# A change to a kernel

A Trainium2 kernel in Tile. Each change is traced through the code before it is run; then its result is given, and at the end why.

## The inputs

From the reference program:

~~~python
D_MODEL = 1024
BATCH = 1
SEQ = 1024
DEPTH = 1
GRID_W = 64
CTX_LEN = 256
N_MIXERS = 2
CONV_WIDTH = 3
GLA_HEADS = 4
GLA_DK_TOT = D_MODEL // 2
GLA_DV_TOT = D_MODEL
GLA_DK = GLA_DK_TOT // GLA_HEADS
GLA_DV = GLA_DV_TOT // GLA_HEADS
GLA_GATE_RANK = 16
GLA_TAU = 16.0
GLA_CHUNK = 64
D_FF = -(-8 * D_MODEL // (3 * 256)) * 256
N_ADA = 6
EPS = 1e-6
kernel_name = "hybrid_conv_gla_diffusion_trunk"
_drawn_inputs = setup_inputs
def setup_inputs(seed: int = 0) -> dict:
    key = jax.random.key(seed)
    ks = jax.random.split(key, 24)
    n_conv = (DEPTH + N_MIXERS - 1) // N_MIXERS
    n_gla = DEPTH // N_MIXERS
    nrm = lambda k, shape, s: jax.random.normal(k, shape, jnp.float32) * s
    d = D_MODEL
    return {
        "x": nrm(ks[0], (BATCH, SEQ, d), 1.0),
        "c": nrm(ks[1], (BATCH, d), 1.0),
        "ctx": nrm(ks[2], (BATCH, CTX_LEN, d), 1.0),
        "c_ctx": nrm(ks[3], (d,), 1.0),
        "ada_w": nrm(ks[4], (DEPTH, d, N_ADA * d), 0.5 * d ** -0.5),
        "ada_b": nrm(ks[5], (DEPTH, N_ADA * d), 0.01),
        "norm1_g": 1.0 + nrm(ks[6], (DEPTH, d), 0.02),
        "norm2_g": 1.0 + nrm(ks[7], (DEPTH, d), 0.02),
        "conv_w_in": nrm(ks[8], (n_conv, d, 3 * d), d ** -0.5),
        "conv_w": nrm(ks[9], (n_conv, CONV_WIDTH, d), CONV_WIDTH ** -0.5),
        "conv_w_out": nrm(ks[10], (n_conv, d, d), d ** -0.5),
        "gla_w_in": nrm(ks[11], (n_gla, d, 2 * GLA_DK_TOT + 2 * GLA_DV_TOT), d ** -0.5),
        "gla_b_r": nrm(ks[12], (n_gla, GLA_DV_TOT), 0.01),
        "gla_w_a1": nrm(ks[13], (n_gla, 2, d, GLA_GATE_RANK), d ** -0.5),
        "gla_w_a2": nrm(ks[14], (n_gla, 2, GLA_GATE_RANK, GLA_DK_TOT), GLA_GATE_RANK ** -0.5),
        "gla_b_a": nrm(ks[15], (n_gla, 2, GLA_DK_TOT), 0.01),
        "gla_norm_g": 1.0 + nrm(ks[16], (n_gla, GLA_DV), 0.02),
        "gla_w_out": nrm(ks[17], (n_gla, GLA_DV_TOT, d), GLA_DV_TOT ** -0.5),
        "ffn_w_in": nrm(ks[18], (DEPTH, d, 2 * D_FF), d ** -0.5),
        "ffn_w_out": nrm(ks[19], (DEPTH, D_FF, d), D_FF ** -0.5),
        "final_g": 1.0 + nrm(ks[20], (d,), 0.02),
    }
def setup_inputs(seed=0):
    import zlib
    import numpy as np
    out = dict(_drawn_inputs(seed))
    spreads = {}
    factors = {'ada_b': 3.418, 'norm1_g': 4.455, 'norm2_g': 34.029, 'final_g': 8.688}
    for name, (base, spread) in spreads.items():
        noise = np.random.default_rng([zlib.crc32(name.encode()), seed]).standard_normal(out[name].shape)
        drawn = base * np.exp(spread * noise) if base else spread * noise
        out[name] = __import__('jax').numpy.asarray(drawn.astype(out[name].dtype))
    for name, factor in factors.items():
        out[name] = (out[name] * factor).astype(out[name].dtype)
    return out
~~~

## The kernel

This version passes the check below.

~~~python
import itertools
from contextlib import ExitStack, nullcontext
import concourse.bass as bass
import concourse.tile as tile
from concourse import mybir
from concourse.masks import make_identity
from concourse._compat import with_exitstack
F32 = mybir.dt.float32
F32R = mybir.dt.float32r
AF = mybir.ActivationFunctionType
ALU = mybir.AluOpType
ENG = mybir.EngineType
P = 128
H = 512
GRID_W = 64
EPS = 1e-6
TERMS = ((0, 0), (0, 1), (1, 0))
@with_exitstack
def trunk_kernel(ctx: ExitStack, tc: tile.TileContext, x, c, ada_w, ada_b, norm1_g, norm2_g,
                 conv_w_in, conv_w, conv_w_out, ffn_w_in, ffn_w_out, final_g, out):
    nc = tc.nc
    x, out = x[0], out[0]
    T, D = x.shape
    KD = D // P
    KH = KD // 2
    NT = T // P
    TH = H // P
    FF = ffn_w_out.shape[1]
    NF = FF // P
    FH = NF // 2
    ada_w = ada_w[0]
    conv_w_in, conv_w_out, conv_w = conv_w_in[0], conv_w_out[0], conv_w[0]
    ffn_w_in, ffn_w_out = ffn_w_in[0], ffn_w_out[0]
    cst = ctx.enter_context(tc.tile_pool(name="cst", bufs=1))
    sb = ctx.enter_context(tc.tile_pool(name="sb", bufs=1))
    dram = ctx.enter_context(tc.tile_pool(name="dram", bufs=1, space=bass.MemoryType.DRAM))
    psp = ctx.enter_context(tc.tile_pool(name="psp", bufs=8, space=bass.MemoryType.PSUM))
    def f(ap):
        return ap.bitcast(F32)
    def t_s(name, shape, dt=F32):
        return sb.tile(shape, dt, name=name, tag="s", bufs=32)
    def t_sr(name, shape):
        return t_s(name, shape, F32R)
    def t_wop(name, shape):
        return sb.tile(shape, F32R, name=name, tag="wop", bufs=8)
    def t_wraw(name, shape):
        return sb.tile(shape, F32, name=name, tag="wraw", bufs=5)
    def t4(name, shape=None):
        return sb.tile(shape or [P, D], F32, name=name, tag="t4", bufs=3)
    def t2(name, shape=None):
        return sb.tile(shape or [P, H], F32, name=name, tag="t2", bufs=6)
    def tiny(name):
        return sb.tile([P, 1], F32, name=name, tag="tiny", bufs=8)
    def bank(name):
        return psp.tile([P, H], F32, name=name, tag="ps")
    def sub(o, a, b):
        return nc.vector.tensor_tensor(o, a, b, op=ALU.subtract)
    def add(o, a, b):
        return nc.vector.tensor_tensor(o, a, b, op=ALU.add)
    def mul(o, a, b):
        return nc.vector.tensor_tensor(o, a, b, op=ALU.mult)
    def split(hi, lo, raw):
        nc.scalar.copy(hi, raw)
        sub(lo, raw, f(hi))
    def in_order(*engines):
        return tc.manual_schedule(engines=set(engines))
    ident = cst.tile([P, P], F32, name="ident")
    ones = cst.tile([P, 1], F32, name="ones")
    mhalf = cst.tile([P, 1], F32, name="mhalf")
    def rows_of(name, vectors):
        rows = t2(name)[:, :P]
        nc.vector.memset(rows, 0.0)
        for r, queue, v in vectors:
            v = v.rearrange("o (k p) -> (o k) p", p=P)
            queue.dma_start(rows[r:r + v.shape[0], :], v)
        return rows
    def columns_of(name, n, rows):
        ps = bank(f"{name}_ps")
        nc.tensor.transpose(ps[:, :P], rows, ident)
        cols = cst.tile([P, n], F32, name=name)
        nc.vector.tensor_copy(cols, ps[:, :n])
        return cols
    R_C, R_G1, R_AB, R_G2, R_CW = 0, KD, 2 * KD, 0, KD
    rows1 = rows_of("rows1", ((R_C, nc.scalar, c), (R_AB, nc.scalar, ada_b), (R_G1, nc.gpsimd, norm1_g)))
    make_identity(nc, ident)
    nc.gpsimd.memset(ones, 1.0)
    nc.gpsimd.memset(mhalf, -0.5)
    rows2 = rows_of("rows2", ((R_G2, nc.gpsimd, norm2_g), (R_CW, nc.gpsimd, conv_w)))
    nc.scalar.activation(rows1[:KD, :], rows1[:KD, :], AF.Silu)
    cols = columns_of("cols", 8 * KD, rows1)
    cs, g1c, ab = cols[:, R_C:R_C + KD], cols[:, R_G1:R_G1 + KD], cols[:, R_AB:]
    ab1 = cst.tile([P, 6 * KD], F32, name="ab1")
    nc.vector.tensor_scalar(ab1, ab, 1.0, None, op0=ALU.add)
    aw = ada_w.rearrange("(k p) (j d) -> p k j d", p=P, j=6)
    class Ada:
        def __init__(self, j0, nj, d0, w, tiles, accs=1):
            self.j0, self.d0, self.w = j0, d0, w
            self.name = f"ada{j0}_{d0}"
            self.acc = [t2(f"{self.name}_acc{i}", [P, nj, w]) for i in range(accs)]
            kk = D // (nj * w)
            self.rows = []
            for k0 in range(0, KD, kk):
                raw = next(tiles)(f"{self.name}_w{k0}", [P, kk, nj, w])
                for j in range(nj):
                    self.last_load = nc.sync.dma_start(raw[:, :, j, :], aw[:, k0:k0 + kk, j0 + j, d0:d0 + w]).ins
                self.rows += [raw[:, i] for i in range(kk)]
            self.done = 0
        def sums(self, n=KD):
            for k in range(self.done, min(self.done + n, KD)):
                acc, by = self.acc[k % len(self.acc)], cs[:, k:k + 1]
                if k < len(self.acc):
                    nc.vector.tensor_scalar(acc, self.rows[k], by, None, op0=ALU.mult)
                else:
                    nc.vector.scalar_tensor_tensor(acc, self.rows[k], by, acc, op0=ALU.mult, op1=ALU.add)
                self.done = k + 1
        def total(self):
            self.ps = []
            for i in range(self.w // P):
                ps = bank(f"{self.name}_ps{i}")
                for j in range(2):
                    for n, acc in enumerate(self.acc):
                        nc.tensor.matmul(ps[:, j:j + 1], lhsT=acc[:, j, i * P:(i + 1) * P], rhs=ones,
                                         start=n == 0, stop=n == len(self.acc) - 1)
                self.ps.append(ps)
        def columns(self, i, g, scale, shift):
            ps, k, j0 = self.ps[i], self.d0 // P + i, self.j0
            nc.vector.tensor_scalar(scale[:, k:k + 1], ps[:, 1:2], ab1[:, (j0 + 1) * KD + k:(j0 + 1) * KD + k + 1],
                                    g[:, k:k + 1], op0=ALU.add, op1=ALU.mult)
            nc.vector.tensor_scalar(shift[:, k:k + 1], ps[:, 0:1], ab[:, j0 * KD + k:j0 * KD + k + 1], None, op0=ALU.add)
        def row(self, to):
            ps = bank(f"{self.name}_ps")
            nc.tensor.matmul(ps[0:1, :], lhsT=ones, rhs=self.acc[0][:, 0, :], start=True, stop=True)
            b = t2(f"{self.name}_b")
            nc.gpsimd.dma_start(b[0:1, :], ada_b[0:1, self.j0 * D + self.d0:self.j0 * D + self.d0 + self.w])
            add(b[0:1, :], ps[0:1, :], b[0:1, :])
            nc.gpsimd.dma_start(to[:, self.d0:self.d0 + self.w], b[0:1, :])
    scale1, shift1, scale2, shift2 = [cst.tile([P, KD], F32, name=n) for n in ("scale1", "shift1", "scale2", "shift2")]
    def rstd_of(sums, name):
        ms = tiny(f"{name}_ms")
        nc.gpsimd.tensor_scalar(ms, sums, 1.0 / D, EPS, op0=ALU.mult, op1=ALU.add)
        r = tiny(f"{name}_r")
        nc.gpsimd.tensor_tensor(r, ms, mhalf, op=ALU.pow)
        return r
    QUARTER = {(0, 0): "11", (0, 1): "12", (1, 0): "21", (1, 1): "22"}
    A = {}
    def a_tiles(name, kp):
        A[name, kp] = [t_sr(f"A{name}{s}{kp}", [P, 2, H]) for s in "hl"]
        return A[name, kp]
    def operand(name, kp, raw):
        split(*a_tiles(name, kp), raw)
    xT = [[t_s(f"xT{h}_{kp}", [P, 2, H]) for kp in range(KH)] for h in range(2)]
    class Tokens:
        def __init__(self, t):
            self.t, self.h, self.i, self.ps = t, t // TH, t % TH, {}
            self.x = t_s(f"x{t}", [P, D])
            nc.sync.dma_start(self.x, x[t * P:(t + 1) * P, :])
        def squares(self):
            self.ss = tiny(f"x{self.t}_ss")
            nc.scalar.activation(xT[1][self.i].rearrange("p k t -> p (k t)"), self.x, AF.Square, accum_out=self.ss)
        def rstd(self):
            self.r = rstd_of(self.ss, f"x{self.t}")
        def scale(self):
            if self.h == 0 or self.i > 1:
                nc.vector.tensor_scalar(self.x, self.x, self.r, None, op0=ALU.mult)
            else:
                nc.scalar.mul(self.x, self.x, self.r)
        def transposes(self, g):
            self.ps[g] = bank(f"xT{self.t}_{g}")
            for i in range(4):
                k = 4 * g + i
                nc.tensor.transpose(self.ps[g][:, i * P:(i + 1) * P], self.x[:, k * P:(k + 1) * P], ident)
        def copies(self, g, vector=(False, False)):
            for kp, vector in zip((2 * g, 2 * g + 1), vector):
                o = xT[self.h][kp][:, :, self.i * P:(self.i + 1) * P]
                src = self.ps[g][:, (kp % 2) * 2 * P:(kp % 2 + 1) * 2 * P].rearrange("p (k t) -> p k t", k=2)
                if vector:
                    nc.vector.tensor_copy(o, src)
                else:
                    nc.scalar.copy(o, src)
    def h_of(k, h):
        hi, lo = A[QUARTER[h, k // KH], k % KH // 2]
        return hi[:, k % 2, :], lo[:, k % 2, :]
    def modulate1(k, h):
        o = xT[h][k // 2][:, k % 2, :]
        nc.scalar.activation(o, o, AF.Identity, scale=scale1[:, k:k + 1], bias=shift1[:, k:k + 1])
        nc.scalar.copy(h_of(k, h)[0], o)
    def low1(k, h):
        hi, lo = h_of(k, h)
        sub(lo, xT[h][k // 2][:, k % 2, :], f(hi))
    C0 = 2
    JS = (2, 1, 0)
    for h in range(1):
        for kp in range(2):
            a_tiles("11", kp), a_tiles("12", kp)
    w0, w0raw, ps0 = [None] * KD, [None] * KD, {}
    def load0(k):
        w0raw[k] = t_wraw(f"w0r_{k}", [P, 3, C0 * P])
        nc.sync.dma_start(w0raw[k], conv_w_in[k * P:(k + 1) * P, :].rearrange("p (j n) -> p j n", j=3)[:, :, :C0 * P])
    def high0(k):
        w0[k] = [(t_sr if k % 2 else t_wop)(f"w0{s}_{k}", [P, 3, C0 * P]) for s in "hl"]
        nc.scalar.copy(w0[k][0], w0raw[k])
    def low0(k):
        sub(w0[k][1], w0raw[k], f(w0[k][0]))
    def term0(k, h, cts=range(C0)):
        for ct in cts:
            for j in JS:
                if k == 0:
                    ps0[ct, j, h] = bank(f"u{ct}_{j}_{h}")
                for i, (wi, hi) in enumerate(TERMS):
                    mm = nc.tensor.matmul(ps0[ct, j, h], lhsT=w0[k][wi][:, j, ct * P:(ct + 1) * P], rhs=h_of(k, h)[hi],
                                          start=(k == 0 and i == 0), stop=(k == KD - 1 and i == 2))
        return mm.ins
    vd = dram.tile([KD, P, T], F32, name="vd")
    def convolve(ct, u, cv):
        cw = [cwc[:, t * KD + ct:t * KD + ct + 1] for t in range(3)]
        nc.scalar.mul(cv, u, cw[1])
        u3 = u.rearrange("p (r w) -> p r w", w=GRID_W)
        cv3 = cv.rearrange("p (r w) -> p r w", w=GRID_W)
        nc.vector.scalar_tensor_tensor(cv3[:, :, 1:], u3[:, :, :-1], cw[0], cv3[:, :, 1:], op0=ALU.mult, op1=ALU.add)
        nc.vector.scalar_tensor_tensor(cv3[:, :, :-1], u3[:, :, 1:], cw[2], cv3[:, :, :-1], op0=ALU.mult, op1=ALU.add)
    first = {}
    def gated0(ct, h):
        u = first[ct, h] = t2(f"u{ct}_{h}")
        nc.scalar.copy(u, ps0[ct, 2, h])
        mul(u, ps0[ct, 1, h], u)
    def mixed0(ct, h):
        cv = t2(f"cv{ct}_{h}")
        convolve(ct, first[ct, h], cv)
        mul(cv, ps0[ct, 0, h], cv)
        nc.gpsimd.dma_start(vd[ct, :, h * H:(h + 1) * H], cv)
    class Pair:
        PLAN = {"P1": ("X", "11"), "P6": ("X", "S2"), "P7": ("X", "S3"), "P4": ("X", "22"), "P2": ("Y", "12"),
                "P5": ("Z", "S1"), "P3": ("Z", "S4")}
        def __init__(self, name, columns, tile=t_wop):
            self.name, self.w, self.banks, self.raw, self.done = name, {}, {}, [], []
            for j, src in enumerate(columns):
                raw = t_wraw(f"wr_{name}_{j}", [P, KD, P])
                self.last_load = nc.sync.dma_start(raw, src.rearrange("(k p) n -> p k n", p=P)).ins
                self.raw.append(raw)
            self.weight("P1", self.raw[0][:, :KH, :], tile)
            self.weight("P2", self.raw[0][:, KH:, :], tile)
        def weight(self, pname, raw, tile=t_wop):
            w = self.w[pname] = tile(f"B{pname}_{self.name}", [P, 2, KH, P])
            split(w[:, 0], w[:, 1], raw)
        def weights(self, tile=t_wop):
            (b11, b21), (b12, b22) = [(raw[:, :KH, :], raw[:, KH:, :]) for raw in self.raw]
            sub(b11, b12, b11)
            self.weight("P5", b11, tile)
            self.weight("P3", b22)
            sub(b12, b22, b12)
            sub(b22, b22, b11)
            self.weight("P6", b22, tile)
            self.weight("P7", b12, tile)
            sub(b21, b21, b22)
            self.weight("P4", b21, tile)
        def products(self, *names):
            for name in names:
                into, aname = self.PLAN[name]
                first = into not in self.banks
                if first:
                    self.banks[into] = bank(f"{into}_{self.name}")
                ps, w = self.banks[into], self.w[name]
                for kp in range(2):
                    for kk in range(2):
                        for i, (wi, hi) in enumerate(TERMS):
                            mm = nc.tensor.matmul(ps, lhsT=w[:, wi, 2 * kp + kk, :], rhs=A[aname, kp][hi][:, kk, :],
                                                  start=(first and kp == 0 and kk == 0 and i == 0),
                                                  stop=(kp == 1 and kk == 1 and i == 2),
                                                  skip_group_check=not first)
                self.last_mm = mm.ins
                self.done.append(name)
                self.after(name, ps)
        def after(self, name, ps):
            if name == "P1":
                self.e = t4(f"e_{self.name}")
                self.p1, self.u2 = self.e[:, :H], self.e[:, H:]
                nc.scalar.copy(self.p1, ps)
            elif name == "P6":
                nc.scalar.copy(self.u2, ps)
            elif name == "P7":
                self.u3 = t2(f"u3_{self.name}")
                nc.scalar.copy(self.u3, ps)
                if "Z" in self.banks:
                    self.c22(self.banks["Z"], self.u3)
            elif name == "P5" and "P7" in self.done:
                self.c22(ps, self.u3)
            elif name == "P2":
                self.c11(ps, self.p1)
            elif name == "P4":
                self.c21(ps)
            elif name == "P3":
                self.c12(ps, self.u2)
                self.finish()
        def finish(self):
            pass
    def in_turn(pairs, count, between=None):
        prev, pairs = None, itertools.islice(pairs, count)
        for p in itertools.chain(pairs, [None]):
            started = p is not None and "X" in p.banks
            if p is not None:
                if started and "P6" not in p.w:
                    p.weights()
                p.products("P6" if started else "P1")
            if prev is not None:
                prev.products("P4", "P3")
                if between:
                    between(prev)
            if p is not None:
                count -= 1
                if "P6" not in p.w:
                    p.weights()
                for name in ("P2", "P6", "P5", "P7") if count else ("P6", "P2", "P7", "P5"):
                    if name not in p.done:
                        p.products(name)
            prev = p
    class Mix(Pair):
        def __init__(self, ct, j, prev):
            self.ct, self.j, self.prev = ct, j, prev
            self.o = prev.o if prev else {}
            super().__init__(f"m{ct}_{j}", [conv_w_in[:, j * D + (ct + i) * P:j * D + (ct + i + 1) * P] for i in range(2)],
                             t_sr if ct == C0 and j > 0 else t_wop)
        def to(self, i, h):
            if self.j == 2 and i not in self.o:
                self.o[i] = t_s(f"u{self.ct + i}", [P, 2, H])
            return self.o[i][:, h, :]
        def c11(self, ps, p1):
            if self.j == 2:
                add(self.to(0, 0), ps, p1)
            else:
                add(p1, ps, p1)
                mul(self.to(0, 0), self.to(0, 0), p1)
        def c21(self, ps):
            if self.j == 2:
                nc.scalar.copy(self.to(0, 1), ps)
            else:
                mul(self.to(0, 1), ps, self.to(0, 1))
        def c22(self, ps, u3):
            if self.j == 2:
                add(self.to(1, 1), ps, u3)
            else:
                add(u3, ps, u3)
                mul(self.to(1, 1), self.to(1, 1), u3)
        def c12(self, ps, u2):
            if self.j == 2:
                add(self.to(1, 0), ps, u2)
            else:
                add(u2, ps, u2)
                mul(self.to(1, 0), self.to(1, 0), u2)
        def finish(self):
            if self.j == 1:
                for i in range(2):
                    cv = t_s(f"cv{self.ct + i}", [P, 2, H])
                    convolve(self.ct + i, self.o[i].rearrange("p h t -> p (h t)"), cv.rearrange("p h t -> p (h t)"))
                    self.o[i] = cv
            elif self.j == 0:
                for i in range(2):
                    nc.gpsimd.dma_start(vd[self.ct + i].rearrange("p (h t) -> p h t", h=2), self.o[i])
    def operands(raw):
        s1 = [t_wraw(f"S1_{kp}", [P, 2, H]) for kp in range(2)]
        for kp in range(2):
            add(s1[kp], raw[1][kp], raw[1][kp + 2])
            operand("S1", kp, s1[kp])
        yield
        for kp in range(2):
            sub(s1[kp], s1[kp], raw[0][kp])
            operand("S2", kp, s1[kp])
        yield
        for kp in range(2):
            sub(raw[1][kp], raw[0][kp], raw[1][kp])
            operand("S3", kp, raw[1][kp])
        yield
        for kp in range(2):
            sub(raw[0][kp + 2], raw[0][kp + 2], s1[kp])
            operand("S4", kp, raw[0][kp + 2])
        yield
    def mixes():
        for ct in range(C0, KD, 2):
            p = None
            for j in JS:
                p = Mix(ct, j, p)
                yield p
    with in_order(ENG.SP, ENG.DVE, ENG.Activation, ENG.PE):
        xs = [Tokens(t) for t in range(TH)]
        spans = [(0, 1, (t_s, t_s)), (1, 1, (t_s, t_s)), (2, 2, (t4, t4, t4, t_wraw)), (4, 2, (t_s,) * 4),
                 (6, 2, (t4, t4, t4, t_wraw))]
        def piece():
            k, n, tiles = spans.pop(0)
            p = Ada(0, 2, k * P, n * P, iter(tiles), 2)
            p.ks = range(k, k + n)
            for kk in p.ks:
                load0(kk)
            return p
        def columns(p):
            if KD - 1 in p.ks:
                high0(KD - 1)
            for i, k in enumerate(p.ks):
                p.columns(i, g1c, scale1, shift1)
                modulate1(k, 0)
                if KD - 1 not in p.ks:
                    high0(k + 1)
        p, r = piece(), piece()
        for i in range(TH):
            xs[i].squares()
            xs[i].rstd()
        for i in range(TH):
            if i == TH - 1:
                p.sums(3)
            xs[i].scale()
            for g in range(2):
                xs[i].transposes(g)
                if i < TH - 1:
                    xs[i].copies(g)
        p.sums()
        high0(0)
        for g in range(2):
            xs[-1].copies(g)
        low0(0)
        p.total()
        columns(p)
        while r:
            then = piece() if spans else None
            n = KD // len(p.ks)
            for k in p.ks:
                r.sums(n)
                low1(k, 0)
                low0(k + 1)
                if k == p.ks[-1]:
                    r.total()
                term0(k, 0)
            if not then:
                xs = [Tokens(TH + i) for i in range(TH)]
                for i in range(TH):
                    xs[i].squares()
                    xs[i].rstd()
            columns(r)
            p, r = r, then
        for i in range(TH):
            xs[i].scale()
        low0(KD - 1)
        low1(KD - 2, 0)
        low1(KD - 1, 0)
        mix = mixes()
        def transposed(i):
            for g in range(2):
                xs[i].transposes(g)
                xs[i].copies(g, (False, True))
        cols2 = columns_of("cols2", 4 * KD, rows2)
        g2c, cwc = cols2[:, R_G2:R_G2 + KD], cols2[:, R_CW:]
        term0(KD - 2, 0)
        transposed(0), transposed(1)
        two = [next(mix) for _ in range(2)]
        term0(KD - 1, 0)
        gated0(0, 0)
        transposed(2), transposed(3)
        mixed0(0, 0)
        two[0].products("P1")
        gated0(1, 0)
        two[1].products("P1")
        mixed0(1, 0)
        for m in two:
            m.products("P2")
    for kp in range(2):
        a_tiles("21", kp), a_tiles("22", kp)
    for k in range(KD):
        modulate1(k, 1)
        low1(k, 1)
        term0(k, 1)
    ops = operands(xT)
    next(ops)
    for ct in range(C0):
        gated0(ct, 1)
        mixed0(ct, 1)
    for _ in ops:
        pass
    g_rows = [dram.tile([1, D], F32, name=f"g{n}_row") for n in (1, 2)]
    pieces = [(2, 1, 0, H), (2, 1, H, H)] + [(3, 2, d0, 2 * P) for d0 in range(0, D, 2 * P)]
    pending = []
    small = itertools.cycle([t_wraw])
    def finish_piece(p=None):
        a = pending.pop(0)
        with tc.issue_after(p.last_mm) if p else nullcontext():
            if a.j0 == 3:
                a.total()
                for i in range(len(a.ps)):
                    a.columns(i, g2c, scale2, shift2)
            else:
                a.row(g_rows[a.j0 == 5])
    def start_piece(p):
        with tc.issue_after(p.last_load):
            a = Ada(*pieces.pop(0), small)
        a.sums()
        pending.append(a)
    def between_mixes(p):
        if pending and p.j == 2:
            finish_piece(p)
        if pending and p.j == 0:
            finish_piece(p)
        if pieces and p.j != 1:
            start_piece(p)
    in_turn(itertools.chain(two, mix), 9, between_mixes)
    wo = []
    for k in range(KD):
        raw = t_wraw(f"wor_{k}", [P, D])
        nc.sync.dma_start(raw, conv_w_out[k * P:(k + 1) * P, :])
        wo.append([t_sr(f"wo{s}_{k}", [P, D]) for s in "hl"])
        split(*wo[k], raw)
    g1 = t_wraw("g1", [P, D])
    nc.gpsimd.dma_start(g1, g_rows[0].broadcast_to([P, D]))
    x1d = dram.tile([T, D], F32, name="x1d")
    h2 = [[None] * KH, [None] * KH]
    def h2_of(t, xn):
        h, ts = t // TH, slice((t % TH) * P, (t % TH + 1) * P)
        for g in range(2):
            ps2 = bank(f"x1T{t}_{g}")
            for i in range(4):
                k = 4 * g + i
                nc.tensor.transpose(ps2[:, i * P:(i + 1) * P], xn[:, k * P:(k + 1) * P], ident)
            for i in range(4):
                k = 4 * g + i
                if t % TH == 0 and k % 2 == 0:
                    h2[h][k // 2] = t_s(f"h2_{k}_{h}", [P, 2, H])
                o, src = h2[h][k // 2][:, k % 2, ts], ps2[:, i * P:(i + 1) * P]
                if i % 2:
                    nc.scalar.activation(o, src, AF.Identity, scale=scale2[:, k:k + 1], bias=shift2[:, k:k + 1])
                else:
                    nc.vector.tensor_scalar(o, src, scale2[:, k:k + 1], shift2[:, k:k + 1], op0=ALU.mult, op1=ALU.add)
    def v_tile(t, parts):
        hi, lo = [t_wop(f"v{s}_t{t}", [P, KD, P]) for s in "hl"]
        for a, b in parts:
            nc.sync.dma_start(f(lo[:, a:b, :]), vd[a:b, :, t * P:(t + 1) * P].rearrange("k p t -> p k t"))
            split(hi[:, a:b, :], lo[:, a:b, :], f(lo[:, a:b, :]))
        return hi, lo
    ys, vt, xr = {}, {}, {}
    def y_steps(t, ks, at=None, then=None):
        if t not in ys:
            ys[t] = [bank(f"y{t}_{n}") for n in range(2)]
        for k in ks:
            for n in range(2):
                for i, (vi, wi) in enumerate(TERMS):
                    mm = nc.tensor.matmul(ys[t][n], lhsT=vt[t][vi][:, k, :], rhs=wo[k][wi][:, n * H:(n + 1) * H],
                                          start=(k == 0 and i == 0), stop=(k == KD - 1 and i == 2))
            if k == at:
                with tc.issue_after(mm.ins):
                    then()
    def residual(t):
        xt = t4(f"xr{t}")
        nc.sync.dma_start(xt, x[t * P:(t + 1) * P, :])
        x1 = t4(f"x1_{t}")
        last = t == NT - 1
        ss = [tiny(f"x1_{t}_ss{n}") for n in range(1 + last)]
        for n in range(2):
            ns = slice(n * H, (n + 1) * H)
            mul(x1[:, ns], ys[t][n], g1[:, ns])
            add(x1[:, ns], x1[:, ns], xt[:, ns])
            if last:
                nc.scalar.activation(xt[:, ns], x1[:, ns], AF.Square, accum_out=ss[n])
        if last:
            add(ss[0], ss[0], ss[1])
        else:
            nc.scalar.activation(xt, x1, AF.Square, accum_out=ss[0])
        nc.gpsimd.dma_start(x1d[t * P:(t + 1) * P, :], x1)
        r = rstd_of(ss[0], f"x1_{t}")
        if last:
            nc.vector.tensor_scalar(xt[:, :H], x1[:, :H], r, None, op0=ALU.mult)
            nc.scalar.mul(xt[:, H:], x1[:, H:], r)
        else:
            nc.scalar.mul(xt, x1, r)
        xr[t] = xt
    K0 = KD - 2
    for t in range(2):
        vt[t] = v_tile(t, ((0, K0), (K0, KD)))
        y_steps(t, range(K0))
    while pending:
        finish_piece()
    for t in range(2):
        vt[t + 2] = v_tile(t + 2, ((0, KD),))
        y_steps(t, range(K0, KD))
        residual(t)
    for t in range(2, NT):
        if t + 2 < NT:
            vt[t + 2] = v_tile(t + 2, ((0, KD),))
        def then():
            h2_of(t - 1 if t > 2 else 0, xr[t - 1 if t > 2 else 0])
        y_steps(t, range(KD), 6 if t == 3 else 4, then)
        if t == 2:
            h2_of(1, xr[1])
        residual(t)
        if t == TH + 1:
            for kp in range(2):
                operand("11", kp, h2[0][kp])
    for kp in range(2):
        operand("12", kp, h2[0][kp + 2])
    class Gate(Pair):
        def __init__(self, ft):
            self.ft = ft
            super().__init__(f"f{ft}", [ffn_w_in[:, j * FF + ft * P:j * FF + (ft + 1) * P] for j in range(2)])
        def c11(self, ps, p1):
            self.sa = t2(f"sa_{self.ft}")
            add(self.sa, ps, p1)
            nc.scalar.activation(self.sa, self.sa, AF.Silu)
        def c21(self, ps):
            self.sc = t2(f"sc_{self.ft}")
            nc.scalar.activation(self.sc, ps, AF.Silu)
        def c22(self, ps, u3):
            add(u3, ps, u3)
        def c12(self, ps, u2):
            add(u2, ps, u2)
        def finish(self):
            at = self.at = t_s(f"a_{self.ft}", [P, 2, H])
            mul(at[:, 1, :], self.u3, self.sc)
            mul(at[:, 0, :], self.u2, self.sa)
    ad = {n: dram.tile([FH, P, H], F32, name=f"ad_{n}") for n in ("11", "12", "22", "S1", "S2", "S3", "S4")}
    acts = {}
    sums_left = []
    def spill(p):
        i = p.ft % FH
        acts[p.ft] = p.at
        if p.ft < FH:
            nc.gpsimd.dma_start(ad["11"][i], p.at[:, 0, :])
            return
        nc.gpsimd.dma_start(ad["12"][i], p.at[:, 0, :])
        nc.gpsimd.dma_start(ad["22"][i], p.at[:, 1, :])
        if i == FH - 1:
            sums_left.append(i)
        else:
            spill_sums(i)
    def spill_sums(i):
        a, at = acts.pop(i), acts.pop(i + FH)
        sx, sy = t_s(f"asx_{i}", [P, 2, H]), t_s(f"asy_{i}", [P, 2, H])
        add(sx[:, 0, :], a[:, 1, :], at[:, 1, :])
        sub(sx[:, 1, :], sx[:, 0, :], a[:, 0, :])
        sub(sy[:, 0, :], a[:, 0, :], a[:, 1, :])
        sub(sy[:, 1, :], at[:, 0, :], sx[:, 1, :])
        nc.gpsimd.dma_start(ad["S1"][i], sx[:, 0, :])
        nc.gpsimd.dma_start(ad["S2"][i], sx[:, 1, :])
        nc.gpsimd.dma_start(ad["S3"][i], sy[:, 0, :])
        nc.gpsimd.dma_start(ad["S4"][i], sy[:, 1, :])
    order = [ft for i in range(FH) for ft in (i, i + FH)]
    two = [Gate(ft) for ft in order[:2]]
    for p in two:
        p.weights(t_sr)
    three = two + [Gate(order[2])]
    three[2].weights()
    for p in two:
        p.products("P1")
    h2_of(NT - 1, xr[NT - 1])
    three[2].products("P1")
    for p in three:
        p.products("P2")
    ops = operands(h2)
    next(ops)
    for p in three:
        p.products("P5")
    next(ops)
    for p in two:
        p.products("P6")
    next(ops)
    for p in two:
        p.products("P7")
    for kp in range(2):
        operand("22", kp, h2[1][kp + 2])
    for p in two:
        p.products("P4")
    next(ops)
    for p in two:
        p.products("P3")
        spill(p)
    pieces += [(5, 1, 0, H), (5, 1, H, H)]
    def between_gates(p):
        spill(p)
        if pending:
            finish_piece(p)
        elif pieces:
            start_piece(p)
    in_turn(itertools.chain(three[2:], map(Gate, order[3:])), NF - 2, between_gates)
    queued = []
    def load(o, src):
        with tc.issue_after(queued[-1]) if queued else nullcontext():
            queued.append(nc.sync.dma_start(o, src).ins)
    ksteps = [(k, min(2, FH - k)) for k in range(0, FH, 2)]
    wq = {"11": (0, 0), "12": (0, 1), "21": (1, 0), "22": (1, 1)}
    tchain = {}
    def wsource(pname, k, n):
        def part(name, where=t_wraw):
            o = where(f"w3_{pname}_{name}_{k}", [P, 2, H])
            kh, nh = wq[name]
            r0 = (kh * FH + k) * P
            load(o[:, :n], ffn_w_out[r0:r0 + n * P, nh * H:(nh + 1) * H].rearrange("(k p) n -> p k n", p=P))
            return o[:, :n]
        if pname == "P1":
            return part("11")
        if pname == "P2":
            o = part("21")
            sub(tchain[k], o, tchain[k])
            return o
        if pname == "P3":
            return part("22")
        if pname == "P5":
            tchain[k] = part("12", t_s)
            sub(tchain[k], tchain[k], part("11"))
        elif pname == "P6":
            sub(tchain[k], part("22"), tchain[k])
        elif pname == "P7":
            o = part("22")
            sub(o, o, part("12"))
            return o
        return tchain[k]
    top, bot = [None] * TH, [None] * TH
    L, R = slice(0, H), slice(H, D)
    def x1_part(t, name, cols, tile):
        x1 = tile(f"{name}{t}", [P, cols.stop - cols.start])
        load(x1, x1d[t * P:(t + 1) * P, cols])
        return x1
    def residual_part(t, z, to, x1, cols):
        mul(to, z, g2[:, cols])
        add(to, to, x1)
        i = 2 * t + (cols is R)
        nc.scalar.activation(x1, to, AF.Square, accum_out=parts[:, i:i + 1])
    parts = cst.tile([P, 2 * NT], F32, name="parts")
    x1b = [None] * TH
    def top_left(t):
        zl = top[t][:, L]
        residual_part(t, zl, zl, x1_part(t, "x1l", L, t2), L)
        mul(zl, zl, fg[:, L])
    def rstd_sum(t):
        s = tiny(f"z{t}_ss")
        add(s, parts[:, 2 * t:2 * t + 1], parts[:, 2 * t + 1:2 * t + 2])
        return rstd_of(s, f"z{t}")
    def epilogue(pname, t, z):
        if pname == "P1":
            top[t] = t_s(f"top{t}", [P, D])
            nc.scalar.copy(top[t][:, L], z)
        elif pname == "P5":
            bot[t] = t_s(f"bot{t}", [P, D])
            nc.scalar.copy(bot[t][:, R], z)
        elif pname == "P6":
            nc.scalar.copy(top[t][:, R], z)
        elif pname == "P2":
            add(top[t][:, L], z, top[t][:, L])
            add(top[t][:, R], top[t][:, R], bot[t][:, R])
            if t < 2:
                top_left(t)
        elif pname == "P7":
            nc.scalar.copy(bot[t][:, L], z)
            x1 = x1b[t] = x1_part(t + TH, "x1", slice(0, D), t_s)
            zr = bot[t][:, R]
            add(zr, bot[t][:, L], zr)
            residual_part(t + TH, zr, zr, x1[:, R], R)
            mul(zr, zr, fg[:, R])
            if t >= 2:
                top_left(t)
        elif pname == "P3":
            zr = top[t][:, R]
            add(zr, z, zr)
            residual_part(t, zr, zr, x1_part(t, "x1r", R, t2), R)
            r = rstd_sum(t)
            nc.vector.scalar_tensor_tensor(zr, zr, r, fg[:, R], op0=ALU.mult, op1=ALU.mult)
            nc.scalar.mul(top[t][:, L], top[t][:, L], r)
            nc.gpsimd.dma_start(out[t * P:(t + 1) * P, :], top[t])
        else:
            zl, rows = bot[t][:, L], out[(t + TH) * P:(t + TH + 1) * P]
            residual_part(t + TH, z, zl, x1b[t][:, L], L)
            r = rstd_sum(t + TH)
            nc.vector.scalar_tensor_tensor(zl, zl, r, fg[:, L], op0=ALU.mult, op1=ALU.mult)
            nc.scalar.mul(bot[t][:, R], bot[t][:, R], r)
            nc.sync.dma_start(rows[:, L], zl)
            nc.scalar.dma_start(rows[:, R], bot[t][:, R])
    zx = [None] * TH
    done = None
    for pname, aname in (("P1", "11"), ("P5", "S1"), ("P6", "S2"), ("P2", "12"), ("P7", "S3"), ("P3", "S4"), ("P4", "22")):
        into_x = pname in ("P1", "P6", "P7", "P4")
        fresh = pname == "P1" or not into_x
        zs = zx if into_x else [None] * TH
        if fresh:
            zs[:] = [bank(f"z{pname}_{t}") for t in range(TH)]
        ops = []
        final = pname == "P4"
        def weights3(k, n):
            wr = wsource(pname, k, n)
            wt = t_sr if final and k >= 8 else t_wop
            w = [wt(f"w3{s}_{pname}_{k}", [P, 2, H])[:, :n] for s in "hl"]
            nc.scalar.copy(w[0], wr)
            return w, wr
        def tokens3(k, n):
            hi, lo = [t_sr(f"a3{s}_{pname}_{k}", [P, 2, H])[:, :n] for s in "hl"]
            load(f(lo), ad[aname][k:k + n].rearrange("k p t -> p k t"))
            nc.scalar.copy(hi, f(lo))
            return (hi, lo), f(lo)
        def low3(k):
            for (hi, lo), raw in ops[k // 2]:
                sub(lo, raw, f(hi))
        def steps(t, k):
            (a, _), (w, _) = ops[k // 2]
            for i, (ai, wi) in enumerate(TERMS):
                mm = nc.tensor.matmul(zs[t], lhsT=a[ai][:, k % 2, t * P:(t + 1) * P], rhs=w[wi][:, k % 2, :],
                                      start=(fresh and k == 0 and i == 0), stop=(k == FH - 1 and i == 2),
                                      skip_group_check=not fresh)
            return mm.ins
        early = {k: weights3(k, n) for k, n in ksteps[:2]} if pname == "P1" else {}
        group = TH - 1 if final else TH
        for k, n in ksteps:
            ops.append((tokens3(k, n), early.get(k) or weights3(k, n)))
            if k >= 2:
                low3(k - 2)
                while sums_left:
                    spill_sums(sums_left.pop())
                for kk in range(k - 2, k):
                    for t in range(group):
                        steps(t, kk)
                if done and k // 2 - 1 < TH:
                    epilogue(done[0], k // 2 - 1, done[1][k // 2 - 1])
            if pname == "P6" and k == 4:
                g2, fg = t_s("g2", [P, D]), t_s("fg", [P, D])
                load(g2, g_rows[1].broadcast_to([P, D]))
                load(fg, final_g.rearrange("(o d) -> o d", o=1).broadcast_to([P, D]))
        low3(FH - 1)
        for t in range(group):
            mm = steps(t, FH - 1)
        if final:
            for t in range(group):
                epilogue(pname, t, zs[t])
            with tc.issue_after(mm):
                for k in range(FH):
                    steps(TH - 1, k)
            epilogue(pname, TH - 1, zs[TH - 1])
        done = (pname, zs)
_INS = ["x", "c", "ada_w", "ada_b", "norm1_g", "norm2_g", "conv_w_in", "conv_w", "conv_w_out",
        "ffn_w_in", "ffn_w_out", "final_g"]
_OUTS = [((1, 1024, 1024), "float32")]
def kernel(**inputs):
    import numpy as _np
    import concourse.bacc as _bacc
    import concourse.tile as _tile
    from concourse import mybir as _mybir
    from concourse.bass_utils import run_bass_kernel_spmd as _run
    nc = _bacc.Bacc("TRN2", target_bir_lowering=False, num_devices=1)
    arrays, args = {}, []
    for name in _INS:
        a = _np.ascontiguousarray(inputs[name])
        arrays[f"in_{name}_dram"] = a
        args.append(nc.dram_tensor(f"in_{name}_dram", a.shape, _mybir.dt.from_np(a.dtype), kind="ExternalInput").ap())
    for i, (shape, dtype) in enumerate(_OUTS):
        dt = _mybir.dt.from_np(_np.dtype(dtype))
        args.append(nc.dram_tensor(f"out_{i}_dram", shape, dt, kind="ExternalOutput").ap())
    with _tile.TileContext(nc) as tc:
        trunk_kernel(tc, *args)
    r = _run(nc, [arrays], core_ids=[0])
    got = tuple(r.results[0][f"out_{i}_dram"] for i in range(len(_OUTS)))
    return got[0]
~~~

## The check

Each version is built for the chip and then run in the instruction-level simulator with its race detector on. The run must end, and the outputs must be finite and agree with the reference within bounds. A version can fail by a data race, a semaphore race, a deadlock, NaN or inf, wrong values, a read of memory that it has not written, or a refusal by the build. The simulator fills memory that was never written with NaN and refuses most reads of bytes that still belong to an earlier tile. Tile gives a tile its slot at its first write; tiles of one tag take their slots in the order in which the code first writes them, while other ready work may be reordered; a deadlock over slots is found when the kernel is built.

## Change 1, to the kernel above

~~~diff
--- before.py
+++ after.py
@@ -594,6 +594,10 @@
         def __init__(self, ft):
             self.ft = ft
             super().__init__(f"f{ft}", [ffn_w_in[:, j * FF + ft * P:j * FF + (ft + 1) * P] for j in range(2)])
+        def weights(self, tile=t_wop):
+            super().weights(tile)
+            if self.ft == order[-1]:
+                start_output()
         def c11(self, ps, p1):
             self.sa = t2(f"sa_{self.ft}")
             add(self.sa, ps, p1)
@@ -672,7 +676,6 @@
             finish_piece(p)
         elif pieces:
             start_piece(p)
-    in_turn(itertools.chain(three[2:], map(Gate, order[3:])), NF - 2, between_gates)
     queued = []
     def load(o, src):
         with tc.issue_after(queued[-1]) if queued else nullcontext():
@@ -705,6 +708,28 @@
             sub(o, o, part("12"))
             return o
         return tchain[k]
+    PRODUCTS = {"P1": "11", "P5": "S1", "P6": "S2", "P2": "12", "P7": "S3", "P3": "S4", "P4": "22"}
+    def weights3(pname, k, n):
+        wr = wsource(pname, k, n)
+        wt = t_sr if pname == "P4" and k >= 8 else t_wop
+        hi, lo = [wt(f"w3{s}_{pname}_{k}", [P, 2, H])[:, :n] for s in "hl"]
+        nc.scalar.copy(hi, wr)
+        return hi, lo, wr
+    def tokens3(pname, k, n):
+        hi, lo = [t_sr(f"a3{s}_{pname}_{k}", [P, 2, H])[:, :n] for s in "hl"]
+        load(f(lo), ad[PRODUCTS[pname]][k:k + n].rearrange("k p t -> p k t"))
+        nc.scalar.copy(hi, f(lo))
+        return hi, lo, f(lo)
+    def low3(hi, lo, raw):
+        sub(lo, raw, f(hi))
+    early = {}
+    def start_output():
+        for k, n in ksteps[:2]:
+            early[k] = tokens3("P1", k, n), weights3("P1", k, n)
+            if k == 0:
+                for operand3 in early[k]:
+                    low3(*operand3)
+    in_turn(itertools.chain(three[2:], map(Gate, order[3:])), NF - 2, between_gates)
     top, bot = [None] * TH, [None] * TH
     L, R = slice(0, H), slice(H, D)
     def x1_part(t, name, cols, tile):
@@ -767,7 +792,7 @@
             nc.scalar.dma_start(rows[:, R], bot[t][:, R])
     zx = [None] * TH
     done = None
-    for pname, aname in (("P1", "11"), ("P5", "S1"), ("P6", "S2"), ("P2", "12"), ("P7", "S3"), ("P3", "S4"), ("P4", "22")):
+    for pname in PRODUCTS:
         into_x = pname in ("P1", "P6", "P7", "P4")
         fresh = pname == "P1" or not into_x
         zs = zx if into_x else [None] * TH
@@ -775,33 +800,22 @@
             zs[:] = [bank(f"z{pname}_{t}") for t in range(TH)]
         ops = []
         final = pname == "P4"
-        def weights3(k, n):
-            wr = wsource(pname, k, n)
-            wt = t_sr if final and k >= 8 else t_wop
-            w = [wt(f"w3{s}_{pname}_{k}", [P, 2, H])[:, :n] for s in "hl"]
-            nc.scalar.copy(w[0], wr)
-            return w, wr
-        def tokens3(k, n):
-            hi, lo = [t_sr(f"a3{s}_{pname}_{k}", [P, 2, H])[:, :n] for s in "hl"]
-            load(f(lo), ad[aname][k:k + n].rearrange("k p t -> p k t"))
-            nc.scalar.copy(hi, f(lo))
-            return (hi, lo), f(lo)
-        def low3(k):
-            for (hi, lo), raw in ops[k // 2]:
-                sub(lo, raw, f(hi))
+        def low(k):
+            for operand3 in ops[k // 2]:
+                low3(*operand3)
         def steps(t, k):
-            (a, _), (w, _) = ops[k // 2]
+            a, w = ops[k // 2]
             for i, (ai, wi) in enumerate(TERMS):
                 mm = nc.tensor.matmul(zs[t], lhsT=a[ai][:, k % 2, t * P:(t + 1) * P], rhs=w[wi][:, k % 2, :],
                                       start=(fresh and k == 0 and i == 0), stop=(k == FH - 1 and i == 2),
                                       skip_group_check=not fresh)
             return mm.ins
-        early = {k: weights3(k, n) for k, n in ksteps[:2]} if pname == "P1" else {}
         group = TH - 1 if final else TH
         for k, n in ksteps:
-            ops.append((tokens3(k, n), early.get(k) or weights3(k, n)))
-            if k >= 2:
-                low3(k - 2)
+            now = early.pop(k, None)
+            ops.append(now or (tokens3(pname, k, n), weights3(pname, k, n)))
+            if k > 2 or k == 2 and pname != "P1":
+                low(k - 2)
                 while sums_left:
                     spill_sums(sums_left.pop())
                 for kk in range(k - 2, k):
@@ -813,7 +827,7 @@
                 g2, fg = t_s("g2", [P, D]), t_s("fg", [P, D])
                 load(g2, g_rows[1].broadcast_to([P, D]))
                 load(fg, final_g.rearrange("(o d) -> o d", o=1).broadcast_to([P, D]))
-        low3(FH - 1)
+        low(FH - 1)
         for t in range(group):
             mm = steps(t, FH - 1)
         if final:
~~~

### Trace

1. The diff, in order.
 - `Gate.weights` is new. It calls `super().weights(tile)`, then `start_output()` when `self.ft == order[-1]`.
 - The `in_turn` call for the gates moves below `load`, `ksteps`, `tchain`, `wsource` and the new helpers.
 - `PRODUCTS` replaces the tuple list. `weights3`, `tokens3` and `low3` move out of the loop and touch tags `wop`, `s` and `wraw`.
 - `start_output` fills `early` with tokens and weights for k=0 and k=2 of P1, and makes the low parts of k=0.
 - The loop takes `early.pop(k, None)`. Its block condition changes from `k >= 2` to `k > 2 or k == 2 and pname != "P1"`.
 - `steps` unpacks triples, and the last low call is `low(FH - 1)`.

2. Names and order. D_FF is 2816, so NF=22 and FH=11. `order` is 0, 11, 1, 12, ..., 10, 21, and `order[-1]` is 21. The first three gates call `weights` before `start_output` exists, but their `ft` values are 0, 11 and 1, so the test is false. Gate 21 runs inside the moved `in_turn`, when `queued`, `load`, `ksteps`, `tchain`, `early` and `low3` are all bound. `PRODUCTS` holds P1, P5, P6, P2, P7, P3, P4 with 11, S1, S2, 12, S3, S4, 22, the same sequence and pairing as before. The names resolve.

3. Does the early read of `ad["11"]` reach unwritten DRAM? `tokens3("P1", 0, 2)` and `tokens3("P1", 2, 2)` read blocks 0 to 3. `spill` writes `ad["11"][i]` after gates 0, 1, 2 and 3, all traced long before gate 21. These are DRAM tiles, so Tile tracks the write-then-read dependency and adds the semaphore. Closed.

4. Slots of `s`, 32 in all. The gates hold A tiles for 11, 12, 22, S1, S2, S3 and S4: 7 × 2 × 2 = 28. In `in_turn`, gate 21 issues P1, then gate 10 issues P4 and P3 and is spilled, then gate 21's `weights` runs. At that point `a_10` is held, making 29. The token tiles want 4, and 3 slots are free. The last reader of the four A11 tiles is gate 21's P1, already traced, so those four can be released as well. That gives 7 for the 4 token tiles, and one remains for `a_21` even before P6, P2, P7 and P5 free more. No cycle.

5. Slots of `wop`, 8 in all. Gate 21 uses seven: P1, P2, P5, P3, P6, P7, P4. The output weights then write h0, l0 and h2. One slot is the eighth and one comes from gate 21's finished P1. h2 may have to await P6 or P2 of gate 21. Those matmuls read weights already made and A tiles already made. P6 also follows the copy of P1 out of bank X, traced earlier. Neither depends on h2, so the wait ends. `wraw` holds 2 for gate 21 plus at most 2 for k=0 and k=2, out of 5. The l2 tile is first written at `low(2)`, after h4, as it was before.

6. Triples. `tokens3` and `weights3` return `(hi, lo, raw)`. `low3(*operand3)` does `sub(lo, raw, f(hi))`. For tokens, raw is `f(lo)`, an in-place subtract as before. In `steps`, `a[ai]` with `ai` 0 or 1 picks hi or lo. Both VectorE inputs are in SBUF and start at partition 0. The new operands are legal.

7. The loop for P1, by hand, with `ksteps` = (0,2), (2,2), (4,2), (6,2), (8,2), (10,1).
 - k=0: `early` gives the first operands. The condition is false.
 - k=2: `early` gives the second. `k > 2` is false and `pname != "P1"` is false, so the block is skipped.
 - k=4: `low(2)`, then `for kk in range(k - 2, k)` gives kk 2 and 3.
 - k=6, 8, 10: kk 4,5, then 6,7, then 8,9.
 - After the loop: `low(10)` and `steps(t, FH - 1)` with kk 10.

8. Is only `low(k - 2)` skipped at k=2, since k=0's low parts were made by `start_output`? No. The context lines below it, `while sums_left:` and `for kk in range(k - 2, k): for t in range(group): steps(t, kk)`, have the same indentation and belong to the same `if`. So `steps(t, 0)` and `steps(t, 1)` are skipped as well. Does `start_output` issue them? It calls only `tokens3`, `weights3` and `low3`. No other line issues P1 for kk 0 and 1.

9. Consequence in PSUM. P1 is fresh: `zs[:] = [bank(f"zP1_{t}") ...]` names four new tiles. The first matmul into each is now kk=2, i=0, with `start=(fresh and k == 0 and i == 0)` false. `skip_group_check=not fresh` is false, so the group check stays on. The eight banks were used by the gates, whose matmuls covered all 128 partitions and 512 columns. The Trainium skill's PSUM page states that a matmul without `first_mm` accumulates wherever the has-written bit is set, and that matmul writes set the bits while VectorE and ScalarE accesses do not clear them. The new tile's first write therefore adds onto what an earlier gate bank left. That is a read of another tile's data within the accumulate, on every schedule.

10. Remaining places. `sums_left` is now drained at k=4 of P1. S1 is first loaded in P5, so it is written in time, and `a_10` and `a_21` stay held until then. The `done` epilogues do not apply in P1, since `done` is None. For P5 onward k=2 satisfies the condition and all kk 0 to 10 run, with P5, P2 and P3 starting their banks. X products P6, P7 and P4 accumulate on P1's bank and inherit the fault.

11. Weighing. The slot counts, DRAM order and names close. The certain fault is that `zP1_t` never gets its starting matmul and loses kk 0 and 1. If the stale accumulate were let through, the sums would be wrong in every output row. The simulator follows written bits and refuses bytes of an earlier tile, and the group check is on for these matmuls. The accumulate onto another tile's bytes is met before any output comparison. The forecast is a refused stale read at the first P1 matmul of the output product, with wrong values as the second possibility.

Verdict before the run: it reads memory that it has not written, or goes out of bounds (chance of passing: 2 in 100).

### Result

The version read memory that it had not written, or went out of bounds.

~~~text
RuntimeError: Attempt to read data for psum tensor zP1_0_6218 (id: 176) accessed memory that's potentially conflicting with
  - X_f20_5768 (line 55, id: 167)
~~~

## Trying a fix

Steps 8 and 9 found this fault: `zP1_0_6218` (id 176) is accumulated into without a start and meets `X_f20_5768` (id 167), gate 20's X tile. The repair must keep `steps` and `spill_sums` at k=2, skipping only the repeated `low(0)` for P1.

~~~diff
--- before.py
+++ after.py
@@ -815,6 +815,7 @@
             now = early.pop(k, None)
             ops.append(now or (tokens3(pname, k, n), weights3(pname, k, n)))
-            if k > 2 or k == 2 and pname != "P1":
-                low(k - 2)
+            if k >= 2:
+                if k > 2 or pname != "P1":
+                    low(k - 2)
                 while sums_left:
                     spill_sums(sums_left.pop())
~~~

P1 again issues kk 0 to 10, and kk 0 starts each of its four banks, so no stale sum is read. The low parts of k=0 are still made once, in `start_output`. The remaining risk is slots: h0 and l0 of `wop` now stay held until kk 1, but their readers come before h4 and need no later tile. The sums of gates 10 and 21 return to k=2, after both spills. A pass is likely. Chance of passing: 90 in 100.

The patched version passed the check.

The patched version passed; it was not run on a chip. The run confirms that the starting matmul was what was missing and that the slots suffice with h0 and l0 held until kk 1. The patch cures the fault: it keeps the early tokens, weights and low parts of k=0 and adds no order.

## Why change 1 failed

The deciding rule is from the PSUM page of the Trainium skill: a matmul without the start flag adds where the written bit is set. Before the change `if k >= 2:` issued kk 0 in every product, and in the products with `fresh` true, P1 included, kk 0 carries the start flag.

A chip would be harmed (not run): bits set by gate matmuls stay set, stale sums are added, two of P1's eleven k blocks are missing, and P6, P7 and P4 continue in the same bank.

The trace in hindsight. The forecast was right. Step 8 decided it, by seeing that the matmul loop shares the `if` with `low(k - 2)`; step 9 carried that to the missing start flag.

Step 4 is false in one count: "one remains for `a_21`". The 3 free slots and the 4 of the A11 tiles make 7, and 4 token tiles leave 3. The conclusion of no cycle does not change, and the pass of the patched version bears it out.

The first result settles the choice left in step 11 between a refused read and wrong values. It adds the owner of the stale bytes, where the trace said only "an earlier gate bank".

To carry over. When a prologue takes over part of a loop's first trip and the loop's condition is narrowed, list every statement under that condition, and check that each one that the prologue does not do is still issued, the matmul that starts a PSUM group among them.
